# A change to a kernel

A Trainium2 kernel in raw Bass. Each change is traced through the code before it is run; then its result is given, and at the end why.

## The inputs

From the reference program:

~~~python
D_MODEL = 1024
BATCH = 1
SEQ = 256
DEPTH = 2
DEC_BATCH = 8
DEC_SEQ = 1
PAST_LEN = 2048
PAGE_SIZE = 128
S5_WIDTH = D_MODEL // 2
S5_GROUP = 16
S5_GROUPS = S5_WIDTH // S5_GROUP
S5_STATE = 64
GDN_HEAD_DIM = 128
GDN_WIDTH = D_MODEL // 2
GDN_HEADS = GDN_WIDTH // GDN_HEAD_DIM
GDN_CONV = 4
GDN_CHUNK = 64
QKV_WIDTH = 3 * GDN_WIDTH
D_FF = (7 * D_MODEL) // 2
N_EXPERTS = 8
TOP_K = 2
N_DENSE = (DEPTH + 1) // 2
N_MOE = DEPTH // 2
N_MOD = 6
NORM_EPS = 1e-6
L2_EPS = 1e-6
IN_SIZES = (S5_WIDTH, QKV_WIDTH, GDN_WIDTH, GDN_HEADS, GDN_HEADS, D_MODEL, D_MODEL)
IN_COLS = S5_WIDTH + QKV_WIDTH + GDN_WIDTH + 2 * GDN_HEADS + 2 * D_MODEL
kernel_name = 'hybrid_s5_gdn_adaln_moe_step'
~~~

The reference program's inputs, by name, type and shape:

~~~text
x_prompt: float32 [1, 256, 1024]
x_sample: float32 [8, 1, 1024]
c_prompt: float32 [1, 1024]
c_sample: float32 [8, 1024]
state_s5_re: float32 [2, 8, 32, 64]
state_s5_im: float32 [2, 8, 32, 64]
state_gdn: float32 [2, 8, 4, 128, 128]
state_conv: float32 [2, 8, 3, 1536]
g_mix: float32 [2, 1024]
g_ffn: float32 [2, 1024]
g_final: float32 [1024]
w_ada: float32 [2, 1024, 6144]
b_ada: float32 [2, 6144]
w_in: float32 [2, 1024, 4616]
s5_lambda_re: float32 [2, 32, 64]
s5_lambda_im: float32 [2, 32, 64]
s5_log_dt: float32 [2, 32]
s5_b_re: float32 [2, 32, 64, 16]
s5_b_im: float32 [2, 32, 64, 16]
s5_c_re: float32 [2, 32, 16, 64]
s5_c_im: float32 [2, 32, 16, 64]
s5_d: float32 [2, 512]
w_s5_glu: float32 [2, 512, 2048]
gdn_conv_w: float32 [2, 4, 1536]
gdn_a_log: float32 [2, 4]
gdn_dt_bias: float32 [2, 4]
gdn_norm_w: float32 [2, 128]
w_gdn_out: float32 [2, 512, 1024]
w_out: float32 [2, 1024, 1024]
w_ffn_gate_up: float32 [1, 1024, 7168]
w_ffn_down: float32 [1, 3584, 1024]
w_router: float32 [1, 1024, 8]
b_router: float32 [1, 8]
w_exp_gate_up: float32 [1, 8, 1024, 7168]
w_exp_down: float32 [1, 8, 3584, 1024]
~~~

## The kernel

This version passes the check below. Parts that the changes do not touch are left out, as marked.

~~~python
import math
from contextlib import ExitStack
import numpy as np
import concourse.bass as bass
from concourse import mybir
ALU = mybir.AluOpType
ACT = mybir.ActivationFunctionType
AX = mybir.AxisListType
F32 = mybir.dt.float32
F32R = mybir.dt.float32r
I32 = mybir.dt.int32
P = 128
D = 1024
SEQ = 256
NB = 8
N = SEQ + NB
KD = D // P
DEPTH = 2
S5W = D // 2
G5, C5, ST = 32, 16, 64
UT = S5W // P
JT = G5 * ST // P
HD = 128
NH = 4
QT = 3 * NH
# ... lines 26 to 28 left out
FF = 7 * D // 2
FT = FF // P
NE = 8
CAP = 96
PASSES = -(-N // CAP)
EPS = 1e-6
SLOT = 8
RING = 7
SPL = 4
ADA_T = 6 * D // P
ADA_S = KD * 2
# ... lines 40 to 52 left out
UP_S, DOWN_S = 2 * FT * KD // SLOT, FT * KD // SLOT
FFN_S = UP_S + DOWN_S
MIX0_END = ADA_S * (2 + len(ADA_IN[0])) + MIX_S
# ... lines 56 to 66 stand in the diff
               ("lam_re", JT), ("lam_im", JT), ("log_dt", JT), ("a_log", NH), ("dt_bias", NH), ("g_final", KD),
               ("b_router", NE), ("quad", 4)):
    COLS[_n] = (_at, _w)
    _at += _w
NCOL = _at
MASKS = ["ident", "upper", "strict", "blk", "blkT", "lev0", "lev1", "lev2"]
BASE = 16
def trunk_program(nc, x_in, c_in, cols_in, masks_in, iota_in, sel_in, bpk_in, cpk_in, bt_in, s5s_in, gdn_in, conv_in,
                  wab_in, wr_in, w_in, y_out, s5_out, gdnp_out, gdns_out, conv_out):
    with ExitStack() as ctx:
        def sb(name, shape, dt=F32):
            return ctx.enter_context(nc.sbuf_tensor(name, shape, dt))
        sems = {}
        def sem(name):
            if name not in sems:
                sems[name] = ctx.enter_context(nc.semaphore(name))
            return sems[name]
        xT = sb("xT", [P, KD, N])
        hT = sb("hT", [P, KD, N])
        slab = sb("slab", [P, QT * (3 + N) + QT * N])
        raw = slab[:, 0:QT * (3 + N)].rearrange("p (a b) -> p a b", b=3 + N)
        cv = slab[:, QT * (3 + N):].rearrange("p (a b) -> p a b", b=N)
        arena = sb("arena", [P, 2 * FT * N])
        ring = sb("ring", [P, RING, SLOT * P])
        bpk = sb("bpk", [P, UT, 2, P])
# ... lines 92 to 94 left out
        cols = sb("cols", [P, DEPTH, NCOL])
        masks = sb("masks", [P, len(MASKS), P])
        selw = sb("selw", [P, NE, NE])
        ones = sb("ones", [P, P])
# ... lines 99 to 104 left out
        wab = sb("wab", [P, DEPTH, KD, 2 * NH])
        wr = sb("wr", [P, KD, NE])
        s5o = sb("s5o", [P, JT, 2, 1 + NB])
        uh = sb("uh", [P, UT, N], F32R)
        cvo = sb("cvo", [P, QT, 1 + NB, 3])
# ... lines 110 to 116 left out
        mu = sx[:, 3, :]
# ... lines 118 to 128 left out
        ywt = sb("ywt", [P, 1])
        bank = [ctx.enter_context(nc.psum_tensor(f"bank{b}", [P, 512], F32)) for b in range(8)]
        where = lambda t: nc.lookup_mls(t).memorylocations[0].addr
        arena_at, slab_at = where(arena), where(slab)
        def over(name, shape, base, at, dt=F32R):
            return nc.alloc_sbuf_tensor_at(name, shape, dt, offset=base + 4 * at)
# ... lines 135 to 137 left out
        ident, upper, strict, blk, blkT = (masks[:, i, :] for i in range(5))
        def ar(at, *shape):
            n = int(np.prod(shape))
            v = arena[:, at:at + n]
            if len(shape) == 2:
                return v.rearrange("p (a b) -> p a b", b=shape[1])
            if len(shape) == 3:
                return v.rearrange("p (a b c) -> p a b c", b=shape[1], c=shape[2])
            return v
        B1 = 1024
# ... lines 148 to 164 left out
        s_pr = ar(1 * B1, NH, P)
        s0 = ar(5 * B1, NH * NB, P)
# ... lines 167 to 182 left out
        usplit = [(over(f"uhi{i}", [P, SLOT * P], a, b), over(f"ulo{i}", [P, SLOT * P], c, e))
                  for i, (a, b, c, e) in enumerate(upairs)]
        hth, htl = over("hth", [P, 3, D], slab_at, 0), over("htl", [P, 3, D], where(bpk), 0)
# ... lines 186 to 202 stand in the diff
        full = [sem(f"full{b}") for b in range(8)]
# ... lines 204 to 241 left out
        def mm(pe, out, rhs, start, stop):
            first = stream.blk == 0
# ... lines 244 to 255 left out
        def takes(eng, ins, name):
# ... lines 257 to 281 stand in the diff
                body(e, e, e // 2, e, e % 2, None)
            body.finish(NE)
            eng.wait_ge(sem("cnt_done"), 1)
            most = eng.value_load(cnt[0:1, 0:1])
            with eng.If(most > CAP):
                with eng.Fori(1, PASSES) as a:
                    body.begin(a * (NE + 1), a * (NP + 1), a)
                    with eng.Fori(0, NP) as i:
                        for s in range(2):
                            body(a * NE + i * 2 + s, a * (NE + 1) + i * 2 + s, a * (NP + 1) + i, i * 2 + s, s, a)
# ... lines 292 to 301 stand in the diff
        def place_sem(m):
            p = m % ERING
            return landed[(MIX1_END + p) % RING] if p < RING else landed2[p - RING]
        def place_count(q, m):
            p = m % ERING
            before = len([n for n in range(MIX1_END) if n % RING == (MIX1_END + p) % RING]) if p < RING else 0
            return q * (16 * FFN_S // ERING) + 16 * (before + m // ERING + 1)
# ... lines 309 to 330 left out
        def _(pe):
# ... lines 332 to 349 left out
            def project(name, rhs, kt, readers=1):
                ps = open_bank(pe, name, readers)
# ... lines 352 to 364 stand in the diff
                for slot in range(2):
# ... lines 366 to 405 left out
            def ada_slots(n):
                for _ in range(n):
# ... lines 408 to 410 left out
                    first = True
# ... lines 412 to 432 left out
            def mixer(l):
                if l == 0:
# ... lines 435 to 438 left out
                    pe.wait_ge(ld["masks"], 16)
# ... lines 440 to 443 left out
                def h_tile(k):
                    pe.wait_ge(sem("h_act"), KD * l + k + 1)
                    return hT[:, k, :]
                project(("in", l, 0), h_tile, KD)
# ... lines 448 to 454 stand in the diff
                for m in range(UT):
                    taken(pe, ("in", l, m))
                pe.wait_ge(sem("mu_done"), l + 1)
                ps = open_bank(pe, ("bus", l))
# ... lines 459 to 466 stand in the diff
                    if j % 4 == 1:
# ... lines 468 to 598 left out
            def token_sums(name, squares, n):
                ps = open_bank(pe, name)
# ... lines 601 to 608 stand in the diff
                    return lambda h: cv[:, h, P * c:P * c + P]
                def k(c):
                    return lambda h: cv[:, NH + h, P * c:P * c + P]
# ... lines 612 to 707 left out
            def gdn_samples(l, fill):
# ... lines 709 to 718 left out
                for h in range(NH):
# ... lines 720 to 722 left out
                    if h % 2 == 0:
# ... lines 724 to 731 stand in the diff
                ps = open_bank(pe, name)
                close(pe.matmul(ps[:, 0:hb], ones[:, :], sx[:, 0, 0:hb], start=True, stop=True), name)
# ... lines 734 to 767 left out
            def dense():
# ... lines 769 to 775 left out
                            pe.wait_ge(sem("act_done"), it * (BODY // 2) + f if f >= 2 else it * (BODY // 2 - 1 + f) + 1)
# ... lines 777 to 786 left out
                        pe.wait_ge(sem("down_taken"), m - 1)
# ... lines 788 to 797 left out
                pe.wait_ge(sem("down_taken"), KD)
                stream.pos += FFN_S
            def experts_setup():
                pe.wait_ge(ld["route"], 32)
                pe.wait_ge(sem("h_smp"), 4)
                ps = [open_bank(pe, ("rl", g)) for g in range(3)]
                for k in range(KD):
# ... lines 805 to 812 stand in the diff
# ... lines 813 to 831 left out
            class Experts:
# ... lines 833 to 857 stand in the diff
                        self.gather(i, pg)
# ... lines 859 to 866 stand in the diff
                                pe.wait_ge(sem("ye_done"), g * 2 + m // 4 + 1)
# ... lines 868 to 881 left out
# ... lines 882 to 941 stand in the diff
# ... lines 942 to 950 left out
        def _(sp):
# ... lines 952 to 965 left out
            def mixer_slot(l, n0, n1):
                def wait(n):
                    if n == n1 - 1:
                        filled(sp, ("wo", l, KD - 1))
                    else:
                        sp.wait_ge(used, (MIX0_END - 1) * l + n - n0 + 1)
                return wait
            first = ADA_S + RING
            for n in range(first):
                if n >= RING:
                    sp.wait_ge(used, n - RING + 1)
                sp.dma_start(ring[:, n % RING, :], w_in[n]).then_inc(landed[n % RING], 16)
# ... lines 978 to 984 stand in the diff
            sp.dma_start(wr[:, :, :], wr_in).then_inc(ld["route"], 16)
            segment(first, MIX0_END, lambda n: sp.wait_ge(used, n + 1), "slots_used", first)
            segment(MIX0_END, FFN0_END, mixer_slot(0, 0, MIX0_END), "lo_done", 0)
            segment(FFN0_END, MIX1_END, lambda n: sp.wait_ge(sem("lo_done"), n - MIX0_END + 1), "slots_used", MIX0_END - 1)
            m1 = mixer_slot(1, FFN0_END, MIX1_END)
            for n in range(MIX1_END, MIX1_END + RING):
                m1(n - RING)
                sp.dma_start(ring[:, n % RING, :], w_in[n]).then_inc(landed[n % RING], 16)
            def expert_weights(q, e, s0, s1):
                for s in range(s0, s1):
                    if not (s0 and s < ERING):
                        sp.wait_ge(sem("e_used"), q * FFN_S + (s - ERING + 1))
# ... lines 997 to 1011 left out
        def _(act):
# ... lines 1013 to 1021 left out
            def squares(done=None, n=0):
# ... lines 1023 to 1244 left out
                act.wait_ge(sem("act_done"), it * (BODY // 2) + (f + 1))
                act.activation(sg[:, f % 2, :], bank[2 * (f % 2)][:, 0:N], ACT.Silu).then_inc(sem("silu_done"), 1)
                act.wait_ge(sem("act_done"), it * (BODY // 2) + (f + 2))
# ... lines 1248 to 1271 left out
            for g in range(3):
                m = P if g < 2 else NB
                for half in range(2):
                    name = ("ht", g, half)
                    ps = filled(act, name)
                    gives(act.activation(hth[0:m, g, 512 * half:512 * half + 512], ps[0:m, :], ACT.Copy), name)
            act.wait_ge(sem("sel_done"), 1)
            act.activation(rtx[:, 6:9, :], rtx[:, 6:9, :], ACT.Exp).then_inc(sem("rexp_done"), 1)
# ... lines 1280 to 1316 stand in the diff
            root_next()
            squares("x_ffn", KD)
            root(5)
        @block.vector
        def _(v):
# ... lines 1322 to 1433 left out
            def gain_parts():
                W = [P, JT, 32]
# ... lines 1436 to 1453 left out
            def turned_by(o, x, yn, l, done):
                W = [P, JT, 32]
# ... lines 1456 to 1464 left out
            def s5_table_top(l):
                v.wait_ge(sem("tab_half"), l + 1)
                n = HALF // 2
                W = [P, JT, n]
# ... lines 1469 to 1485 left out
            def s5_direct(l):
                name = ("k0", l)
                ps = filled(v, name)[:, 0:UT * 32].rearrange("p (u s) -> p u s", u=UT)
                W = [P, UT, 4, 32]
# ... lines 1490 to 1498 left out
            def s5_samples(l):
# ... lines 1500 to 1506 stand in the diff
                A = [bc(c_(i).rearrange("p (u a) -> p u a", a=4)[:, :, :, None], W) for i in (12, 13, 16, 17)]
# ... lines 1508 to 1522 left out
                tt(si, b, e, ALU.add)
# ... lines 1524 to 1530 stand in the diff
# ... lines 1531 to 1562 left out
            def conv_samples(l):
                W = [P, QT, NB]
                wv = lambda t: bc(col(l, "conv_w", QT * t, QT)[:, :, None], W)
# ... lines 1566 to 1572 stand in the diff
                    tt(e, src, wv(t), ALU.mult)
# ... lines 1574 to 1580 stand in the diff
# ... lines 1581 to 1625 left out
            def samples_in(l):
# ... lines 1627 to 1630 left out
                W = [NB, NH, NB]
# ... lines 1632 to 1904 left out
            def route():
# ... lines 1906 to 1913 left out
                W = [P, 3, NE, NE]
# ... lines 1915 to 1952 left out
            class Experts:
# ... lines 1954 to 1961 left out
                def choose(self, e, a):
                    for t in range(3):
                        m = P if t < 2 else NB
                        for s in range(2):
                            p1 = pick[0:m, 0, t, bass.ds(e + s, 1)]
# ... lines 1967 to 1995 stand in the diff
                    xs, e, gate = self.samples()
                    v.tensor_tensor(e, acc[:, :, SEQ:N], gate, ALU.mult).then_inc(sem("x_spill"), 1)
                    v.wait_ge(sem("x_spill"), a * (KD + 2) - (KD + 1))
                    v.tensor_tensor(xs, xs, e, ALU.add).then_inc(sem("x_spill"), 1)
                    for k in range(KD):
                        self.onto(k, acc[:, k, 0:SEQ]).then_inc(sem("x_spill"), 1)
# ... lines 2002 to 2008 left out
                def early(self, k):
                    if k == 0:
                        v.wait_ge(sem("down_taken"), (NE + 1) * KD)
                        xs, e, gate = self.samples()
                        d(v.tensor_tensor(e, acc[:, :, SEQ:N], gate, ALU.mult))
# ... lines 2014 to 2020 stand in the diff
                    d(v.tensor_tensor(xs, xs, e, ALU.add))
                    for k in range(KD):
                        v.wait_ge(sem("down_full"), g * KD + (KD + k + 1))
                        self.onto(k, bank[LAST[k]][:, 0:SEQ]).then_inc(sem("x_ffn"), 1)
                    v.wait_ge(sem("x_ffn"), 2 * KD)
                    v.tensor_copy(ini[:, 3:4], e[:, 0, 0:1]).then_inc(sem("down_taken"), KD)
                def spilled(self):
                    pass
                def __call__(self, q, g, pg, e, sub, a):
# ... lines 2030 to 2047 stand in the diff
                        self.weigh(e + 1, a)
                        if sub:
                            self.choose(e + 1, a)
            v.memset(ones[:, :], 1.0).then_inc(sem("ones_done"), 1)
            v.wait_ge(ld["masks"], 16)
            mixer(0)
            def low(m, count):
                v.wait_ge(sem("hi_done"), count)
                v.tensor_tensor(wlo[:, m % SPL, :], ring[:, (low.base + m) % RING, :], whi[:, m % SPL, :].bitcast(F32),
                                ALU.subtract).then_inc(sem("lo_done"), 1)
# ... lines 2058 to 2070 left out
            v.tensor_copy(ini[:, 2:3], rstd[:, 0:1]).then_inc(sem("act_done"), 1)
# ... lines 2072 to 2078 left out
                v.wait_ge(sem("silu_done"), it * (BODY // 2) + (f + 1))
                v.tensor_tensor(sg[:, f % 2, :], sg[:, f % 2, :], bank[2 * (f % 2) + 1][:, 0:N],
                                ALU.mult).then_inc(sem("act_done"), 1)
# ... lines 2082 to 2093 left out
                return bank[4 + m % 2], lambda ins: ins.then_inc(sem("down_taken"), 1)
# ... lines 2095 to 2128 left out
        def _(pool):
            def p(ins):
                then(pool, ins, "p")
            def tables(l):
# ... lines 2133 to 2146 left out
                while n < HALF // 2:
                    W = [P, JT, n]
# ... lines 2149 to 2160 left out
            def layer(l):
# ... lines 2162 to 2166 left out
                for b in range(JT // 2):
# ... lines 2168 to 2174 left out
                    p(pool.tensor_tensor(s4, prot, s4, ALU.subtract))
# ... lines 2176 to 2184 stand in the diff
                pool.tensor_tensor(lg[:, :, :], hT[:, :, :], mg[:, :, :].bitcast(F32), ALU.subtract).then_inc(sem("low_in"), 1)
                for i in range(GATE_S):
# ... lines 2187 to 2191 left out
                    hi, lo = usplit[i % len(usplit)]
# ... lines 2193 to 2199 stand in the diff
                    if h == 2:
                        pool.wait_ge(sem("svn_done"), l + 1)
                    part, eg = s0[:, NB * h:NB * h + NB, :], rowb[:, 0, NB * h:NB * h + NB, None]
# ... lines 2203 to 2207 left out
                pool.dma_start(gdns_out[l], s0).then_inc(sem("gs_out"), 16)
# ... lines 2209 to 2221 left out
            p(pool.memset(dcT[:, :].bitcast(F32), 0.0))
            p(pool.memset(yh[:, :].bitcast(F32), 0.0))
# ... lines 2224 to 2231 stand in the diff
def _slots(blocks):
    n = blocks.shape[0]
    return blocks.reshape(n // SLOT, SLOT, P, P).transpose(0, 2, 1, 3).reshape(n // SLOT, P, SLOT * P)
def _flat(tiles):
    return tiles.reshape(-1, P, P)
def _pairs(w):
    b = _blocks(w)
    h = b.shape[0] // 2
    return _flat(np.stack([b[:h], b[h:]], axis=1))
# ... lines 2241 to 2243 left out
def _const():
# ... lines 2245 to 2252 left out
    masks = np.stack([m[n] for n in MASKS], axis=1).astype(np.float32)
    iota = np.broadcast_to(np.arange(PASSES * CAP, dtype=np.float32), (P, PASSES * CAP)).copy()
    sel = np.broadcast_to((np.arange(NE)[None, :] < np.arange(NE)[:, None]).astype(np.float32), (P, NE, NE)).copy()
    return masks, iota, sel
def layouts(i):
    L = range(DEPTH)
    x = np.concatenate([i["x_prompt"][0], i["x_sample"][:, 0]], axis=0)
    c = np.concatenate([i["c_prompt"], i["c_sample"]], axis=0)
    masks, iota, sel = _const()
    feat = lambda v: v.reshape(-1, P).T
    row = lambda v: np.broadcast_to(v[None, :], (P, v.shape[0]))
    cols = []
    for l in L:
        dt = np.repeat(i["s5_log_dt"][l], ST)
        parts = dict(g_mix=feat(i["g_mix"][l]), g_ffn=feat(i["g_ffn"][l]), b_ada=feat(i["b_ada"][l]),
# ... lines 2268 to 2272 left out
        cols.append(np.concatenate([parts[n] for n in COLS], axis=1))
    cols = np.stack(cols, axis=1)
    bpk = np.zeros((DEPTH, UT, 4, 2, C5, 2, 2, ST), np.float32)
# ... lines 2276 to 2284 left out
    bpk = bpk.reshape(DEPTH, UT, P, 2, P).transpose(0, 2, 1, 3, 4)
# ... lines 2286 to 2290 left out
    wab = np.stack([i["w_in"][l][:, ab:ab + 2 * NH].reshape(KD, P, 2 * NH).transpose(1, 0, 2) for l in L], axis=1)
    wr = i["w_router"][0].reshape(KD, P, NE).transpose(1, 0, 2)
# ... lines 2293 to 2295 left out
    parts = [ada(0, 0)]
    for l in L:
# ... lines 2298 to 2305 left out
        fills, late, at = np.concatenate([w[UT + S5_STEPS:], glu], axis=0), ada(*ADA_LATE[l]), 0
# ... lines 2307 to 2311 left out
        parts += [_slots(_flat(_blocks(i["w_gdn_out"][l]))), _slots(_flat(_blocks(i["w_out"][l])))]
# ... lines 2313 to 2319 stand in the diff
                conv=conv, wab=wab, wr=wr, w=w)
OUTS = {"y": (P, KD, N), "s5": (DEPTH, P, JT, 2, 1 + NB), "gdnp": (DEPTH, P, NH, P), "gdns": (DEPTH, P, NH * NB, P),
        "convo": (DEPTH, P, QT, 1 + NB, 3)}
def kernel(**inputs):
# ... lines 2324 to 2331 left out
    for name, shape in OUTS.items():
# ... lines 2333 to 2339 left out
    cv = r["out_convo"].transpose(0, 3, 4, 2, 1).reshape(DEPTH, 1 + NB, 3, QT * P)
# ... lines 2341 to 2343 left out
~~~

## The check

Each version is built for the chip and then run in the instruction-level simulator with its race detector on. The run must end, and the outputs must be finite and agree with the reference within bounds. A version can fail by a data race, a semaphore race, a deadlock, NaN or inf, wrong values, a read of memory that it has not written, or a refusal by the build. The simulator fills memory that was never written with NaN and refuses most reads of bytes that still belong to an earlier tile. The race detector takes semaphore waits and drains, with what follows from them, as order. Queue order serves between TensorE's matmuls and transposes, except in the row-tile case below; on another engine it does not order a compute instruction's write after an earlier compute instruction's read, whatever the distance. It also counts as data races, when nothing orders them, two engines on one PSUM bank and 32-partition quadrant, reads included; two matmuls from different row tiles of one tiling mode into one bank and quadrant; and two Pool instructions in which different Q7 cores both read or both write the same 16 partitions, the cores being counted from each operand's start partition. A wait on an engine's compute instruction covers its earlier compute instructions. Most reads of SBUF or PSUM bytes last written under another tensor's name are refused, padding included.

## Change 1, to the kernel above

~~~diff
--- before.py
+++ after.py
@@ -56,11 +56,10 @@
 FFN0_END = MIX0_END + FFN_S
 MIX1_END = FFN0_END + ADA_S * (1 + len(ADA_IN[1])) + MIX_S
 CH = 512
-BAT = 4
-NCH = FT // BAT
-ERING = 12
-CT = P // 32
-YP = 2
+NCH = FT // 4
+ERING = 14
+TT = CAP // 32
+DQ = D // 4
 COLS = {}
 _at = 0
 for _n, _w in (("g_mix", KD), ("g_ffn", KD), ("b_ada", ADA_T), ("s5_d", UT), ("conv_w", TAPS * QT), ("gdn_w", 1),
@@ -186,17 +185,18 @@
         acc = cv[:, 0:KD, :]
         PAIR = 2 * CAP
         gx = over("gx", [P, KD, PAIR], where(hT), 0, F32)
-        ea = ar(2 * B1, FT, CAP)
-        at_e = 2 * B1 + FT * CAP
-        srow = ar(at_e, 2, BAT, CAP)
-        ys = ar(at_e + 2 * BAT * CAP, KD, CAP)
+        ea = ar(2 * B1, NCH, TT * P)
+        at_e = 2 * B1 + NCH * TT * P
+        erow = ar(at_e, 2, TT, P)
+        srow = ar(at_e + 2 * TT * P, 2, TT, P)
+        ys = ar(at_e + 4 * TT * P, D)
         ring2 = over("ring2", [P, ERING - RING, SLOT * P], where(whi), 0, F32)
-        yh = over("yh", [P, D], arena_at, at_e + 4 * CH)
+        yh = over("yh", [P, D], arena_at, at_e + 5 * CH)
         yl = over("yl", [P, D], slab_at, QT * (3 + N) + KD * N + 4)
-        dcT = over("dcT", [P, N], arena_at, at_e + 4 * CH + D)
-        dsel = over("dsel", [P, 3, PAIR], arena_at, at_e + 4 * CH + D + N)
-        dw = ar(at_e + 4 * CH + D + N + 3 * PAIR, 3, CAP)
-        iota = ar(at_e + 4 * CH + D + N + 3 * PAIR + 3 * CAP, PASSES * CAP)
+        dcT = over("dcT", [P, N], arena_at, at_e + 5 * CH + D)
+        dsel = over("dsel", [P, 3, PAIR], arena_at, at_e + 5 * CH + D + N)
+        dw = ar(at_e + 5 * CH + D + N + 3 * PAIR, 3, CAP)
+        iota = ar(at_e + 5 * CH + D + N + 3 * PAIR + 3 * CAP, PASSES * CAP)
         def col(l, name, i=0, w=None):
             at, width = COLS[name]
             return cols[:, l, at + i:at + i + (width - i if w is None else w)]
@@ -257,25 +257,29 @@
             gives(ins, name)
             b, _, n = group[name]
             eng.wait_ge(free[b], n)
-        LOADS = ("x", "c", "cols", "masks", "iota", "route", "states", "wab")
+        LOADS = ("x", "c", "cols", "masks", "iota", "route", "states")
         for b in range(8):
             sem(f"full{b}")
         ld = {n: sem(f"in_{n}") for n in LOADS}
         block = ctx.enter_context(nc.Block())
         WARM = {("ffn", 0): 11, ("mix", 1): 7, ("ffn", 1): 12}
         LAG = SPL - 1
-        BACK = 1
-        ROWS = 3
-        COMBINE = range(4, 12)
-        DCT = 12
+        TURN = 3
+        ROWS = 0
+        COMBINE = range(4, 8)
+        DCT = 9
         LAST = (0, 1, 2, 3, 5, 6, 7, 0)
         EARLY = range(24, 24 + 4 * KD, 4)
         GATHER = range(UP_S + 6, UP_S + 14, 2)
         NP = NE // 2
         def both(b):
             return b[:, 0:2 * PAIR].rearrange("p (a b) -> p a b", b=PAIR)
-        def four(b):
-            return b[:, 0:BAT * CAP].rearrange("p (a b) -> p a b", b=CAP)
+        def up_bank(c, r):
+            return bank[TT * (c % 2) + r]
+        def down_bank(r):
+            return bank[TT + r]
+        def quarter(j, r):
+            return (j, r) if j < TT else (r, TT)
         def rounds_of(eng, body):
             body.begin(0, 0, None)
             for e in range(NE):
@@ -292,10 +296,10 @@
                     body.end(a * (NE + 1) + NE, a)
                 body.spilled()
         ADAS = [(0, 0)] + ADA_IN[0] + [ADA_LATE[0]] + ADA_IN[1] + [ADA_LATE[1]]
-        def batch_after(m):
-            return [c for c in range(NCH) if m == 2 * BAT * (c + 1)]
-        def half_down_after(m):
-            return [p for p in range(KD // YP) if m == UP_S + FT * YP // SLOT * (p + 1)]
+        def chunk_after(m):
+            return [c for c in range(NCH) if m == KD * (c + 1)]
+        def turned_after(m):
+            return [c for c in range(NCH) if m == KD * (c + 1) + TURN + 1]
         def place(m):
             p = m % ERING
             return ring[:, (MIX1_END + p) % RING, :] if p < RING else ring2[:, p - RING, :]
@@ -352,13 +356,18 @@
                 for k in range(kt):
                     ins = mm(pe, ps[:, 0:N], rhs(k), k == 0, k == kt - 1)
                 close(ins, name)
+            def narrow(out, w, x, start, stop):
+                m = w.shape[1]
+                for a in range(0, m, 32):
+                    b = min(a + 32, m)
+                    ins = pe.matmul(out[a:b, :], w[:, a:b], x, start=start, stop=stop)
+                return ins
             def tok_logits(name, w):
                 ps = open_bank(pe, name)
                 for g in range(3):
                     m = P if g < 2 else NB
                     for k in range(KD):
-                        ins = pe.matmul(ps[0:m, 8 * g:8 * g + 8], hT[:, k, P * g:P * g + m], w[:, k, :],
-                                        start=k == 0, stop=k == KD - 1)
+                        ins = narrow(ps[0:m, 8 * g:8 * g + 8], hT[:, k, P * g:P * g + m], w[:, k, :], k == 0, k == KD - 1)
                 close(ins, name)
             def bu(l, i):
                 ps = [open_bank(pe, ("bu", l, 2 * i + h)) for h in range(2)]
@@ -448,7 +457,7 @@
                 for m in range(1, UT):
                     project(("in", l, m), lambda k: hT[:, k, :], KD)
                 if l == 0:
-                    pe.wait_ge(ld["wab"], 16)
+                    pe.wait_ge(ld["states"], 48)
                 tok_logits(("ab", l), wab[:, l])
                 powers(l)
                 pe.wait_ge(sem("b_in"), 16 * (l + 1))
@@ -459,8 +468,7 @@
                 for i in range(UT):
                     for c in range(2):
                         o = 32 * (2 * i + c)
-                        ins = pe.matmul(ps[:, o:o + 32], bpk[:, i, c, :], mu[:, 32 * i:32 * i + 32],
-                                        start=True, stop=True)
+                        ins = narrow(ps[:, o:o + 32], bpk[:, i, c, :], mu[:, 32 * i:32 * i + 32], True, True)
                 close(ins, ("bus", l))
                 ends = ada_ends(l)
                 for j in range(1, S5_STEPS, 2):
@@ -601,8 +609,7 @@
                 for g in range(3):
                     m = P if g < 2 else NB
                     for i in range(n):
-                        ins = pe.matmul(ps[0:m, n * g + i:n * g + i + 1], squares[:, i, P * g:P * g + m], ones[:, 0:1],
-                                        start=True, stop=True)
+                        ins = narrow(ps[0:m, n * g + i:n * g + i + 1], squares[:, i, P * g:P * g + m], ones[:, 0:1], True, True)
                 close(ins, name)
             def gdn(l, fill):
                 def q(c):
@@ -724,8 +731,7 @@
                         ps = open_bank(pe, name)
                     for b in range(NB):
                         i = h % 2 * NB + b
-                        ins = pe.matmul(ps[:, 2 * i:2 * i + 2], s0[:, h * NB + b, :], cv[:, h:h + NH + 1:NH, SEQ + b],
-                                        start=True, stop=True)
+                        ins = narrow(ps[:, 2 * i:2 * i + 2], s0[:, h * NB + b, :], cv[:, h:h + NH + 1:NH, SEQ + b], True, True)
                     if h % 2:
                         close(ins, name)
                 name = ("sqk", l)
@@ -805,8 +811,7 @@
                     pe.wait_ge(sem("h_act"), 2 * KD + k + 1)
                     for g in range(3):
                         m = P if g < 2 else NB
-                        ins = pe.matmul(ps[g][0:m, 0:NE], hT[:, k, P * g:P * g + m], wr[:, k, :],
-                                        start=k == 0, stop=k == KD - 1)
+                        ins = narrow(ps[g][0:m, 0:NE], hT[:, k, P * g:P * g + m], wr[:, k, :], k == 0, k == KD - 1)
                         if k == KD - 1:
                             close(ins, ("rl", g))
                 for g in range(3):
@@ -833,25 +838,21 @@
                 def gather(self, i, pg):
                     if i == 0:
                         pe.wait_ge(sem("dsel_done"), pg * 1 + 1)
+                    if i >= 2:
+                        pe.wait_ge(sem("gx_done"), pg * 4 + (i - 1))
                     for m in (2 * i, 2 * i + 1):
                         for t in range(3):
                             for src in (hth, htl):
-                                ins = pe.matmul(bank[i][:, PAIR * (m % 2):PAIR * (m % 2) + PAIR],
+                                ins = pe.matmul(bank[6 + i % 2][:, PAIR * (m % 2):PAIR * (m % 2) + PAIR],
                                                 src[:, t, m * P:(m + 1) * P], dsel[:, t, :], start=t == 0 and src is hth,
                                                 stop=t == 2 and src is htl)
                     ins.then_inc(sem("gather_full"), 1)
-                def turn(self, q, p):
-                    pe.wait_ge(sem("e_ys"), q * (KD // YP) + p + 1)
-                    for m in range(YP * p, YP * p + YP):
-                        ins = pe.transpose(bank[4 + m // 4][0:CAP, P * (m % 4):P * (m % 4) + P], ys[:, m, :], ident)
-                    if YP * (p + 1) % 4 == 0:
-                        ins.then_inc(sem("ye_full"), 1)
                 def combine(self, m, g):
                     if m == 0:
                         pe.wait_ge(sem("ye_done"), g * 2 + 2)
                     pe.wait_ge(sem("down_taken"), g * KD + (KD + m - 1))
-                    pe.matmul(bank[4 + m % 2][:, 0:N], yh[:, m * P:(m + 1) * P], dcT[:, :], start=True, stop=False)
-                    pe.matmul(bank[4 + m % 2][:, 0:N], yl[:, m * P:(m + 1) * P], dcT[:, :],
+                    pe.matmul(bank[6 + m % 2][:, 0:N], yh[:, m * P:(m + 1) * P], dcT[:, :], start=True, stop=False)
+                    pe.matmul(bank[6 + m % 2][:, 0:N], yl[:, m * P:(m + 1) * P], dcT[:, :],
                               start=False, stop=True).then_inc(sem("down_full"), 1)
                 def begin(self, g, pg, a):
                     for i in range(4):
@@ -859,8 +860,8 @@
                 def end(self, g, a):
                     for m in range(KD):
                         self.combine(m, g)
+                    pe.wait_ge(sem("down_taken"), g * KD + 2 * KD)
                 def finish(self, g):
-                    self.turn(NE - 1, KD // YP - 1)
                     for t, (n0, n1) in enumerate(((SEQ, N), (0, SEQ))):
                         for m in range(KD):
                             if t == 0 and m % 4 == 0:
@@ -882,60 +883,62 @@
                 def __call__(self, q, g, pg, e, sub, a):
                     expert(self, q, g, pg, sub, a)
             def expert(self, q, g, pg, sub, a):
-                def emptied(c):
-                    if a is not None or q or c >= 2:
-                        pe.wait_ge(sem("act_done"), q * NCH + (FT + 1 + max(c - 1, 0)))
-                def product(out, w, b, x, first, last):
-                    for j in range(CT):
-                        ins = pe.matmul(out[32 * j:32 * j + 32, :], w[:, b * P + 32 * j:b * P + 32 * j + 32], x,
-                                        start=first, stop=last)
-                    return ins
-                if sub == 0:
-                    pe.wait_ge(sem("gx_done"), pg * 4 + 4)
-                mine = slice(CAP * sub, CAP * sub + CAP)
+                def slot_products(s, x, first, last):
+                    w = place(s)
+                    for r in range(TT):
+                        for j in range(4):
+                            t, c = quarter(j, r)
+                            o = up_bank(s // KD, r) if s < UP_S else down_bank(r)
+                            ins = pe.matmul(o[32 * j:32 * j + 32, 0:DQ], x(t), w[:, DQ * c:DQ * c + DQ],
+                                            start=first, stop=last)
+                    ins.then_inc(sem("e_used"), 1)
+                def turn(c):
+                    pe.wait_ge(sem("act_done"), q * NCH + (FT + 1 + c + 1))
+                    if c:
+                        pe.wait_ge(sem("turned_done"), q * NCH + c)
+                    for r in range(TT):
+                        ins = pe.transpose(bank[6][:, P * r:P * r + P], erow[:, c % 2, r, :], ident)
+                    ins.then_inc(sem("turned_full"), 1)
+                mine = CAP * sub
                 for s in range(UP_S):
-                    f, half = s // 2, s % 2
-                    c = f // BAT
+                    c, k = s // KD, s % KD
                     pe.wait_ge(place_sem(s), place_count(q, s))
-                    if s % (2 * BAT) == 0:
-                        emptied(c)
-                    o = bank[2 * (c % 2) + half][:, CAP * (f % BAT):CAP * (f % BAT) + CAP]
-                    for k in range(KD):
-                        ins = product(o, place(s), k, gx[:, k, mine], k == 0, k == KD - 1)
-                    ins.then_inc(sem("e_used"), 1)
-                    if a is None and s == BACK and not (q == 0):
-                        self.turn(q - 1, KD // YP - 1)
+                    if sub == 0 and c == 0 and k % 2 == 0:
+                        pe.wait_ge(sem("gx_done"), pg * 4 + (k // 2 + 1))
+                    if c == 1 and k == 0:
+                        pe.wait_ge(sem("e_ys"), g * 2 + 2)
+                    if c >= 2 and k == 0:
+                        pe.wait_ge(sem("act_done"), q * NCH + (FT + 1 + c - 1))
+                    slot_products(s, lambda t: gx[:, k, mine + 32 * t:mine + 32 * t + 32], k == 0, k == KD - 1)
+                    if k == TURN and c:
+                        turn(c - 1)
                     if s in COMBINE:
-                        self.combine(s - COMBINE[0], g)
+                        if s == COMBINE[0] and sub == 0:
+                            pe.wait_ge(sem("gx_done"), pg * 4 + 4)
+                        for m in (2 * (s - COMBINE[0]), 2 * (s - COMBINE[0]) + 1):
+                            self.combine(m, g)
                     if s == DCT:
                         pe.wait_ge(sem("dw_done"), g * 3 + 3)
-                        pe.wait_ge(sem("down_taken"), g * KD + 2 * KD - 1)
+                        pe.wait_ge(sem("down_taken"), g * KD + 2 * KD)
                         for t in range(3):
                             m = P if t < 2 else NB
-                            ins = pe.transpose(bank[4][0:CAP, P * t:P * t + m], dw[0:m, t, :], ident[0:m, 0:m])
+                            ins = pe.transpose(bank[7][0:CAP, P * t:P * t + m], dw[0:m, t, :], ident[0:m, 0:m])
                         ins.then_inc(sem("dcT_full"), 1)
-                for m in range(KD):
-                    if m % YP == 0 and (a is not None or q or m > YP):
-                        pe.wait_ge(sem("e_ys"), q * (KD // YP) + (m // YP - 1))
-                    for k in range(FT):
-                        b = m * FT + k
-                        s, i = UP_S + b // SLOT, b % SLOT
-                        if i == 0:
-                            pe.wait_ge(place_sem(s), place_count(q, s))
-                        if m == 0 and k % BAT == 0:
-                            pe.wait_ge(sem("act_done"), q * NCH + (FT + 1 + k // BAT + 1))
-                        ins = product(bank[6 + m // YP % 2][:, CAP * (m % YP):CAP * (m % YP) + CAP], place(s), i, ea[:, k, :],
-                                      k == 0, k == FT - 1)
-                        if i == SLOT - 1:
-                            ins.then_inc(sem("e_used"), 1)
-                            for p in half_down_after(s - BACK):
-                                if p == 0:
-                                    pe.wait_ge(sem("dcT_done"), q * 1 + 1)
-                                self.turn(q, p)
-                            if sub and s in GATHER:
-                                self.gather(GATHER.index(s), pg + 1)
-                if a is not None:
-                    self.turn(q, KD // YP - 1)
+                for f in range(FT):
+                    s, c, i = UP_S + f, f // 4, f % 4
+                    pe.wait_ge(place_sem(s), place_count(q, s))
+                    if f == 0:
+                        pe.wait_ge(sem("dcT_done"), q * 1 + 1)
+                    if i == 0:
+                        pe.wait_ge(sem("turned_done"), q * NCH + (c + 1))
+                    at = lambda t: P * i + 32 * t if i < TT else P * t + CAP
+                    slot_products(s, lambda t: ea[:, c, at(t):at(t) + 32], f == 0, f == FT - 1)
+                    if f == TURN:
+                        turn(NCH - 1)
+                    if sub and s in GATHER:
+                        if s == GATHER[0]:
+                            pe.wait_ge(sem("turned_done"), q * NCH + NCH)
+                        self.gather(GATHER.index(s), pg + 1)
             mixer(0)
             rms(("ffn", 0))
             dense()
@@ -978,7 +981,7 @@
             sp.dma_start(cpk[:, :, :, :], cpk_in[0]).then_inc(sem("c5_in"), 16)
             sp.dma_start(bt[:, :, :, :], bt_in[0]).then_inc(sem("bt_in"), 16)
             sp.dma_start(bpk[:, :, :, :], bpk_in[0]).then_inc(sem("b_in"), 16)
-            sp.dma_start(wab[:, :, :, :], wab_in).then_inc(ld["wab"], 16)
+            sp.dma_start(wab[:, :, :, :], wab_in).then_inc(ld["states"], 16)
             sp.dma_start(s5s[:, :, :, :, :], s5s_in).then_inc(ld["states"], 16)
             sp.dma_start(conv0[:, :, :, :, :], conv_in).then_inc(ld["states"], 16)
             sp.dma_start(selw[:, :, :], sel_in).then_inc(ld["route"], 16)
@@ -1280,37 +1283,43 @@
             class Experts:
                 def gathered(self, i, pg):
                     act.wait_ge(sem("gather_full"), pg * 4 + (i + 1))
-                    act.activation(gx[:, 2 * i:2 * i + 2, :], both(bank[i]), ACT.Copy).then_inc(sem("gx_done"), 1)
-                def rows(self, g):
+                    act.activation(gx[:, 2 * i:2 * i + 2, :], both(bank[6 + i % 2]), ACT.Copy).then_inc(sem("gx_done"), 1)
+                def rows(self, g, q, a):
                     act.wait_ge(sem("ywt_done"), g + 1)
+                    if a is not None or q:
+                        act.wait_ge(sem("e_used"), q * FFN_S)
+                        act.wait_ge(sem("ye_done"), g * 2)
+                    for r in range(TT):
+                        ins = act.activation(ys[0:CAP, DQ * r:DQ * r + DQ], down_bank(r)[0:CAP, 0:DQ], ACT.Copy)
+                    ins.then_inc(sem("e_ys"), 1)
+                    act.wait_ge(sem("e_ys"), g * 2 + 2)
                     for half in range(2):
-                        act.wait_ge(sem("ye_full"), g * 2 + (half + 1))
-                        act.activation(yh[0:CAP, 512 * half:512 * half + 512], bank[4 + half][0:CAP, :], ACT.Copy,
+                        act.activation(yh[0:CAP, 512 * half:512 * half + 512], ys[0:CAP, 512 * half:512 * half + 512], ACT.Copy,
                                        scale=ywt[0:CAP, 0:1]).then_inc(sem("yh_done"), 1)
                 def begin(self, g, pg, a):
                     for i in range(4):
                         self.gathered(i, pg)
                 def end(self, g, a):
-                    self.rows(g)
+                    self.rows(g, a * NE + NE, a)
                 def finish(self, g):
-                    self.rows(g)
+                    self.rows(g, NE, None)
                 def spilled(self):
                     act.wait_ge(sem("x_spill"), (KD + 2) * (PASSES - 1))
                 def __call__(self, q, g, pg, e, sub, a):
                     expert(self, q, g, pg, e, sub, a)
             def expert(self, q, g, pg, e, sub, a):
                 for m in range(FFN_S + 1):
-                    for c in batch_after(m):
+                    if m == ROWS:
+                        self.rows(g, q, a)
+                    for c in chunk_after(m):
                         act.wait_ge(sem("e_used"), q * FFN_S + m)
-                        if not (a is None and q == 0 and c < 2):
-                            act.wait_ge(sem("act_done"), q * NCH + (FT + 1 + c - 1))
-                        act.activation(srow[:, c % 2, :, :], four(bank[2 * (c % 2)]), ACT.Silu).then_inc(sem("silu_done"), 1)
-                    for p in half_down_after(m):
-                        act.wait_ge(sem("e_used"), q * FFN_S + m)
-                        act.activation(ys[:, YP * p:YP * p + YP, :],
-                                       bank[6 + p % 2][:, 0:YP * CAP].rearrange("p (a b) -> p a b", b=CAP), ACT.Copy).then_inc(sem("e_ys"), 1)
-                    if m == ROWS:
-                        self.rows(g)
+                        act.wait_ge(sem("act_done"), q * NCH + (FT + c))
+                        for r in range(TT):
+                            ins = act.activation(srow[:, c % 2, r, :], up_bank(c, r)[:, 0:P], ACT.Silu)
+                        ins.then_inc(sem("silu_done"), 1)
+                    for c in turned_after(m):
+                        act.wait_ge(sem("turned_full"), q * NCH + (c + 1))
+                        act.activation(ea[:, c, :], bank[6][:, 0:TT * P], ACT.Copy).then_inc(sem("turned_done"), 1)
                     if sub and m - 1 in GATHER:
                         self.gathered(GATHER.index(m - 1), pg + 1)
             rounds_of(act, Experts())
@@ -1500,7 +1509,7 @@
                 name = ("bus", l)
                 ps = filled(v, name)[:, 0:2 * JT * NB].rearrange("p (u c a b) -> p u c a b", c=2, a=4, b=NB)
                 if l == 0:
-                    v.wait_ge(ld["states"], 32)
+                    v.wait_ge(ld["states"], 48)
                 W = [P, UT, 4, NB]
                 quads = lambda t: t.rearrange("p (u a) b -> p u a b", a=4)
                 a, b, e = (sx[:, i, :].rearrange("p (u a b) -> p u a b", a=4, b=NB) for i in range(3))
@@ -1524,7 +1533,7 @@
                 v.tensor_copy(sr, a).then_inc(sem("s_smp"), 1)
                 v.wait_ge(sem("s_smp"), l + 1)
                 if l:
-                    v.wait_ge(sem("s5_out"), 16)
+                    v.wait_ge(sem("parts_out"), 48)
                 d(v.tensor_copy(s5o[:, :, :, 1:1 + NB], s5s[:, l]))
             def s5_pair(l, b):
                 name = ("bu", l, b)
@@ -1566,7 +1575,7 @@
                 o = cv[:, :, SEQ:N]
                 e = sx[:, 0, 0:QT * NB].rearrange("p (i b) -> p i b", b=NB)
                 if l == 0:
-                    v.wait_ge(ld["states"], 32)
+                    v.wait_ge(ld["states"], 48)
                 tt(o, conv0[:, l, :, :, 0], wv(0), ALU.mult)
                 for t in range(1, TAPS):
                     src = conv0[:, l, :, :, t] if t < 3 else raw[:, :, 3 + SEQ:3 + N]
@@ -1574,7 +1583,7 @@
                     if t < 3:
                         tt(o, o, e, ALU.add)
                 if l:
-                    v.wait_ge(sem("cv_out"), 16)
+                    v.wait_ge(sem("parts_out"), 48)
                 d(v.tensor_copy(cvo[:, :, 0, :], raw[:, :, SEQ:SEQ + 3]))
                 d(v.tensor_copy(cvo[:, :, 1:1 + NB, 0:2], conv0[:, l, :, :, 1:3]))
                 v.tensor_copy(cvo[:, :, 1:1 + NB, 2], raw[:, :, 3 + SEQ:3 + N]).then_inc(sem("cvo_done"), 1)
@@ -1967,29 +1976,38 @@
                             ins = v.tensor_scalar(dsel[0:m, t, CAP * s:CAP * s + CAP], self.columns(m, a), p1, None,
                                                   ALU.is_equal)
                     ins.then_inc(sem("dsel_done"), 1)
-                def rows(self, g):
+                def rows(self, g, q, a):
+                    v.wait_ge(sem("ywt_done"), g + 1)
+                    if a is not None or q:
+                        v.wait_ge(sem("e_used"), q * FFN_S)
+                    for r in range(TT):
+                        ins = v.tensor_copy(ys[32 * r:32 * r + 32, TT * DQ:D], down_bank(r)[CAP:P, 0:DQ])
+                    ins.then_inc(sem("e_ys"), 1)
+                def low(self, g):
                     for half in range(2):
                         i = slice(512 * half, 512 * half + 512)
                         v.wait_ge(sem("yh_done"), g * 2 + (half + 1))
-                        v.scalar_tensor_tensor(yl[0:CAP, i], bank[4 + half][0:CAP, :], ywt[0:CAP, 0:1], yh[0:CAP, i].bitcast(F32),
+                        v.scalar_tensor_tensor(yl[0:CAP, i], ys[0:CAP, i], ywt[0:CAP, 0:1], yh[0:CAP, i].bitcast(F32),
                                                ALU.mult, ALU.subtract).then_inc(sem("ye_done"), 1)
                 def add(self, m, g):
                     v.wait_ge(sem("down_full"), g * KD + (KD + m + 1))
-                    v.tensor_tensor(acc[:, m, :], acc[:, m, :], bank[4 + m % 2][:, 0:N],
+                    v.tensor_tensor(acc[:, m, :], acc[:, m, :], bank[6 + m % 2][:, 0:N],
                                     ALU.add).then_inc(sem("down_taken"), 1)
                 def begin(self, g, pg, a):
                     if a is not None:
                         v.memset(acc, 0.0).then_inc(sem("acc_zero"), 1)
                         v.wait_ge(sem("acc_zero"), a)
                     self.choose(0, a)
-                    v.memset(ywt[:, :], 0.0).then_inc(sem("ywt_done"), 1)
-                    for half in range(2):
-                        v.memset(bank[4 + half][0:CAP, :], 0.0).then_inc(sem("ye_full"), 1)
+                    v.memset(ywt[:, :], 0.0)
+                    for r in range(TT):
+                        ins = v.memset(down_bank(r)[:, 0:DQ], 0.0)
+                    ins.then_inc(sem("ywt_done"), 1)
                     if a is None:
                         route_weights()
                     self.weigh(0, a)
                 def end(self, g, a):
-                    self.rows(g)
+                    self.rows(g, a * NE + NE, a)
+                    self.low(g)
                     for m in range(KD):
                         self.add(m, g)
                     v.wait_ge(sem("down_taken"), g * KD + 2 * KD)
@@ -2014,7 +2032,8 @@
                         d(v.tensor_tensor(xs, xs, e, ALU.add))
                     d(self.onto(k, acc[:, k, 0:SEQ]))
                 def finish(self, g):
-                    self.rows(g)
+                    self.rows(g, NE, None)
+                    self.low(g)
                     xs, e, gate = self.samples()
                     v.wait_ge(sem("smp_full"), 1)
                     d(v.tensor_tensor(e, bank[4][:, 0:KD * NB].rearrange("p (k b) -> p k b", b=NB), gate, ALU.mult))
@@ -2030,18 +2049,21 @@
                     expert(self, q, g, pg, e, sub, a)
             def expert(self, q, g, pg, e, sub, a):
                 for m in range(FFN_S):
-                    for c in batch_after(m):
+                    if m == ROWS:
+                        self.rows(g, q, a)
+                        self.low(g)
+                    for c in chunk_after(m):
                         v.wait_ge(sem("silu_done"), q * NCH + (FT + c + 1))
-                        v.tensor_tensor(ea[:, BAT * c:BAT * c + BAT, :], srow[:, c % 2, :, :], four(bank[2 * (c % 2) + 1]),
-                                        ALU.mult).then_inc(sem("act_done"), 1)
-                    if m == ROWS + 1:
-                        self.rows(g)
+                        for r in range(TT):
+                            ins = v.tensor_tensor(erow[:, c % 2, r, :], srow[:, c % 2, r, :], up_bank(c, r)[:, P:2 * P], ALU.mult)
+                        ins.then_inc(sem("act_done"), 1)
                     if m == DCT + 1:
                         v.wait_ge(sem("dcT_full"), q * 1 + 1)
-                        v.tensor_reduce(ywt[0:CAP, 0:1], bank[4][0:CAP, 0:N], AX.X, ALU.max).then_inc(sem("ywt_done"), 1)
-                        v.tensor_scalar(dcT[0:CAP, :], bank[4][0:CAP, 0:N], 0.0, None, ALU.is_gt).then_inc(sem("dcT_done"), 1)
+                        v.tensor_reduce(ywt[0:CAP, 0:1], bank[7][0:CAP, 0:N], AX.X, ALU.max).then_inc(sem("ywt_done"), 1)
+                        v.tensor_scalar(dcT[0:CAP, :], bank[7][0:CAP, 0:N], 0.0, None, ALU.is_gt).then_inc(sem("dcT_done"), 1)
                     if m - 1 in COMBINE:
-                        self.add(m - 1 - COMBINE[0], g)
+                        for k in (2 * (m - 1 - COMBINE[0]), 2 * (m - 1 - COMBINE[0]) + 1):
+                            self.add(k, g)
                     if a is None and e == NE - 1 and m in EARLY:
                         self.early(EARLY.index(m))
                     if m == UP_S:
@@ -2176,9 +2198,9 @@
                     pool.tensor_copy(pw[:, 5:7, j0:j0 + 3:2].rearrange("p c j -> p j c"),
                                      s4[:, :, :, HALF - 1]).then_inc(sem("s_back"), 1)
                 pool.wait_ge(sem("cvo_done"), l + 1)
-                pool.dma_start(conv_out[l], cvo[:, :, :, :]).then_inc(sem("cv_out"), 16)
+                pool.dma_start(conv_out[l], cvo[:, :, :, :]).then_inc(sem("parts_out"), 16)
                 pool.wait_ge(sem("s5o_done"), l + 1)
-                pool.dma_start(s5_out[l], s5o[:, :, :, :]).then_inc(sem("s5_out"), 16)
+                pool.dma_start(s5_out[l], s5o[:, :, :, :]).then_inc(sem("parts_out"), 16)
                 filled(pool, ("in", l, UT + S5_STEPS + WHOLE - 1))
                 pool.wait_ge(sem("e_done"), NC * (l + 1))
                 pool.wait_ge(sem("high_in"), 2 * l + 1)
@@ -2193,7 +2215,7 @@
                     pool.tensor_tensor(lo[:, :], ring[:, unit_at(l, WHOLE + i) % RING, :], hi[:, :].bitcast(F32),
                                        ALU.subtract).then_inc(sem("vlo_done"), 1)
                 pool.wait_ge(sem("sp_done"), l + 1)
-                pool.dma_start(gdnp_out[l], s_pr).then_inc(sem("sp_out"), 16)
+                pool.dma_start(gdnp_out[l], s_pr).then_inc(sem("parts_out"), 16)
                 taken(pool, ("sgb", l))
                 for h in range(NH):
                     filled(pool, ("skq", l, h // 2))
@@ -2224,8 +2246,7 @@
             p(pool.memset(yl[:, :].bitcast(F32), 0.0))
             p(pool.memset(dsel[:, 2, :].bitcast(F32), 0.0))
             pool.memset(acc, 0.0).then_inc(sem("pad_done"), 1)
-            for n in ("cv_out", "s5_out", "sp_out"):
-                pool.wait_ge(sem(n), 32)
+            pool.wait_ge(sem("parts_out"), 96)
 def _blocks(w):
     K, M = w.shape
     return w.reshape(K // P, P, M // P, P).transpose(2, 0, 1, 3)
@@ -2313,7 +2334,8 @@
         if l == 0:
             parts += [_slots(_pairs(i["w_ffn_gate_up"][0])), _slots(_flat(_blocks(i["w_ffn_down"][0])))]
     for e in range(NE):
-        parts += [_slots(_pairs(i["w_exp_gate_up"][0, e])), _slots(_flat(_blocks(i["w_exp_down"][0, e])))]
+        parts += [i["w_exp_gate_up"][0, e].reshape(KD, P, 2, NCH, 4, P).transpose(3, 0, 1, 4, 2, 5).reshape(UP_S, P, D),
+                  i["w_exp_down"][0, e].reshape(DOWN_S, P, D)]
     w = np.concatenate(parts, axis=0)
     c = np.concatenate([_fm(c), np.zeros((P, KD, 32 - c.shape[0]), np.float32)], axis=2)
     return dict(x=_fm(x), c=c, cols=cols, masks=masks, iota=iota, sel=sel, bpk=bpk, cpk=cpk, bt=bt, s5s=s5, gdn=gdn,
~~~

### Trace

1. Hunks in order.
- Constants: `ERING = 14`, `TT = 3`, `DQ = 256`, `NCH = 7`. BAT, CT and YP go.
- Arena: `ea`, new `erow`, `srow`, `ys`; `yh`, `dcT`, `dsel`, `dw`, `iota` shift by 512 words. `ring2` has 7 slots.
- `wab` load moves to `states`, waits 48.
- Bank maps: up 0..5, down 3..5, turn 6, combine and gather 6/7, DCT 7.
- `narrow` splits matmuls into 32-row outputs in five places.
- PE expert: tokens stationary, weights moving, `turn` through bank 6, `turned_full`/`turned_done`.
- ACT and Vector: `rows`, `low`, chunk loops, turned copy.
- Output DMAs share `parts_out`.
- Host layout of expert weights.

2. Space. `ea` = 7*384 = 2688, as 28*96 was, so at_e = 4736. erow 768, srow 768, ys 1024 sum to 2560 = 5*CH. yh starts at 7296, dcT 8320, dsel 8584, dw 9160, iota 9448 to 9736. The arena holds 14784 words. ring2 grows from 5 to 7 slots from `whi`; the lines that lay other tensors on that region are not printed. It already ran past four `SPL` slots, and 7 fits in eight if `wlo` follows.

3. Host layout. `reshape(KD, P, 2, NCH, 4, P).transpose(3, 0, 1, 4, 2, 5)` gives [7, 8, 128, 4, 2, 128], so slot 8c+k holds four quarters of gate 128 plus up 128. 56 slots match UP_S. Down is 28 slots of [128, 1024]. The values index correctly.

4. Quarters. j < 3 gives (t=j, c=r): tokens 32j in bank r. j = 3 gives (t=r, c=3). After the transpose, block r sits at P*r + 32t and block 3 at P*t + 96. `at` reads exactly those. `rows` puts bank r rows 0:96 at ys columns 256r, and rows 96:128 at ys[32r:32r+32, 768:]. Both agree with `quarter`.

5. `narrow`: does a start flag clear another open group? The Trainium skill's PSUM page says first_mm clears one bank by the written quadrants. In `tok_logits` each g finishes before the next g starts, and within a k step the four outputs are in different quadrants. K stays 128, so there is one row tile. It holds.

6. Up banks. Chunk c writes banks 3*(c%2)+r. c >= 2 waits act_done 29+7q+c-1, which is chunk c-2 multiplied. c = 1 waits `e_ys` 2g+2, so both row copies of banks 3..5 are done. c = 0 for q >= 1 follows `turn(6)`, which waited for chunk 6. Down at f = 0 writes 3..5 after `turn(5)` at slot 51, which waited for chunk 5. No overlap.

7. srow. ACT waits act_done 28+7q+c, the end of chunk c-2. For c = 0 that is only chunk 5 of the last expert, while chunk 6 shares slot 0. Does this race? ACT has passed `turned_full` 7(q-1)+7 at m = 60, and PE gave it after act_done for chunk 6. Closed. For q = 0, c = 1 the value 29 is the dense total FT+1.

8. erow. Vector writes chunk c after silu_done, after e_used 8(c+1). The transpose of c-2 was issued after slot 8(c-1)+3, and matmuls complete in program order. `ea` is written after `turned_full`, which PE issues behind the previous expert's down reads. Down reads wait for turned_done 7q+c+1; the last, f = 24, waits for 7q+7.

9. Banks 6 and 7. Combine m waits down_taken 8g+8+m-1, so add m-2 is done. For m = 0 bank 6 was last read by ACT's turned copy, waited at f = 24, or by gather, closed by `gx_done` pg*4+4. DCT at slot 9 waits for all eight adds. `turn(0)` at slot 11 follows that wait. Gather at 62, 64, 66, 68 follows turned_done 7q+7, and dcT_done for bank 7; i >= 2 waits gx_done 4pg+i-1. In `finish` the bank 6/7 outputs come after ye_done, which stands behind ACT's last `gathered` through yh_done.

10. Row copies. ACT reads partitions 0:96 and Vector 96:128 of the same banks at the same time. They are different quadrants, which the PSUM page allows. Vector's shift from 96 to 0, 32 or 64 stays on quadrant starts, one tensor input in PSUM and output in SBUF.

11. ys reuse. Does Vector's copy overwrite ys after its own `low` read with only queue order? Vector waits e_used 84q; PE reached that after combine waited ye_done 2g, which `low` increments. Closed. ACT waits ye_done 2g, behind Vector's yh_done wait. yh and yl against PE reads are covered by e_used. Every row 0:96 and column of ys is written before it is read.

12. First expert. ywt_done comes after the last bank memset, so ACT and Vector read zeros. PE gather now enters banks 6 and 7 in `begin`. It reads all of hth and htl, so their producers, which empty the ht banks, must be waited for; that wait is in unprinted setup lines. Vector's memset of bank 3 is likewise new; route and ht order before it is not printed.

13. Deadlock. At m = 0 ACT and Vector wait for the previous e_used only, and PE needs e_ys at slot 8 and ye_done at slot 4. Vector adds 0..5 by m = 7; slot 7's e_used comes before combine 6, so chunk 0 at m = 8 can finish, then adds 6 and 7, then DCT. TURN at 59 precedes GATHER at 62 on PE and ACT. Ring counts: 84/14 = 6 uses per expert, which place_count gives.

14. Semaphores. states totals 48 and every printed wait is 48. parts_out totals 48 per layer; layer 1's conv and s5 DMAs follow Vector's increments, given after its own waits, so the 48 is layer 0's. The end waits for 96. An unprinted wait on an old output name would hang, but the printed ones are all renamed.

15. Nothing printed breaks. The riskiest new access is ACT and Vector emptying banks 3..5 while PE runs on; `pe.wait_ge(sem("e_ys"), g * 2 + 2)` closes it. The remaining doubt is the shifted iota/dw addresses, the longer ring2 and setup banks in unprinted lines. The forecast is a pass.

Verdict before the run: it passes the check (chance of passing: 73 in 100).

### Result

The version passed the check. It also gave the right result on a Trainium2 chip.

## Why change 1 passed

A near version failed with a data race:

~~~text
PsumBankConflict: PSUM bank conflict (core 0): PE WRITE(bank6) and the earlier Activation READ(bank6) both use PSUM bank 6, partitions 0-31, and nothing orders them: the earlier instruction is Activation instruction #599 and engine PE is only synchronized with Activation instructions through #598.
Prior Instruction I-22738 : ACT Activation wait:S[turned_full]>=14 out=[dt.float32@arena_set+4352:[[14784, 128], [1, 384]]] in=[dt.float32@bank6_set:[[512, 128], [1, 384]], 0, 1, 0] func=ActivationFunctionType.Copy  update:S[turned_done]++1
[cut]
~~~

From that version to this one:

~~~diff
--- before.py
+++ after.py
@@ -914,4 +914,6 @@
                         turn(c - 1)
                     if s in COMBINE:
+                        if s == COMBINE[0] and sub == 0:
+                            pe.wait_ge(sem("gx_done"), pg * 4 + 4)
                         for m in (2 * (s - COMBINE[0]), 2 * (s - COMBINE[0]) + 1):
                             self.combine(m, g)
@@ -935,4 +937,6 @@
                         turn(NCH - 1)
                     if sub and s in GATHER:
+                        if s == GATHER[0]:
+                            pe.wait_ge(sem("turned_done"), q * NCH + NCH)
                         self.gather(GATHER.index(s), pg + 1)
             mixer(0)
~~~

The riskiest place is bank 6. It now holds the turned chunk, `pe.transpose(bank[6][:, P * r:P * r + P], ...)`, and also the even gathers and combines through `bank[6 + i % 2]` and `bank[6 + m % 2]`.

In an odd expert, `turn(6)` is issued after slot 59 (f = 3), and ACT then reads bank 6 into `ea`. `gather(0)` writes bank 6 after slot 62 (f = 6). By then the down loop has waited only for turned_done 7q+2 (f = 4), and `turn(6)` itself for 7q+6. The loop's 7q+7 wait comes at f = 24, too late. `pe.wait_ge(sem("turned_done"), q * NCH + NCH)` at `GATHER[0]` supplies it.

The near version lacks that line. Its message names an ACT Copy that waits `turned_full` >= 14 and writes at arena+4352. That is q = 1, chunk 6: 2048 + 6*384 = 4352. PE was synchronized one ACT instruction short, through #598. The message does not print the PE instruction, but the code leaves only `gather(0)` of expert 1: `gather(2)` waits `gx_done`, which ACT gives after this copy, and every later write to bank 6 stands behind the wait at f = 24.

The other added line, the `gx_done` wait at `COMBINE[0]`, is not what this message needs. `combine(0)` already waits `ye_done` 2g+2, which stands behind ACT's `rows` through `yh_done`, and `rows` comes after ACT's last `gathered`.

The rule comes from the message, and the PSUM page agrees: two engines on one bank and quadrant, reads included, must be ordered. Matmul order on PE does not order ACT's read.

The trace in hindsight. Step 9 decided it: "Gather at 62, 64, 66, 68 follows turned_done 7q+7". That is the order the near version lacks. Step 15 ranks the emptying of banks 3..5 as riskier, but bank 6 was already closed.

One step is false. Step 13 says ACT and Vector at m = 0 "wait for the previous e_used only". Both also wait `ywt_done` g+1, and ACT also waits `ye_done` 2g and `e_ys` 2g+2; none closes a cycle.

Steps 2, 9 (the `finish` outputs), 12 and 14 (old names) leaned on left-out lines. The pass settles ring2's length, the shifted addresses, the setup order before the new gather banks and the old semaphore names for the simulator. The chip run gave the right result.

To carry over. When a change puts several uses on one PSUM bank, list for each new matmul or transpose the last ACT or Vector read of that bank, and check that the count waited before that write reaches that read, not just the previous chunk's.
